# A change to a kernel

A Trainium2 kernel in raw Bass. Each change is traced through the code before it is run; then its result is given, and at the end why.

## The inputs

From the reference program:

~~~python
D_MODEL = 2048
BATCH = 1
SEQ = 256
DEPTH = 1
N_HEADS = 8
HEAD_DIM = 128
ATTN_DIM = N_HEADS * HEAD_DIM
IDX_HEADS = 16
IDX_DIM = 64
TOPK_MAX = 256
Q_BLOCK = 128
NUM_BUCKETS = 32
MAX_DISTANCE = 128
CONV_CH = 1024
CONV_WIDTH = 31
D_FF = 5632
FFN_RES_WEIGHT = 0.5
EPS = 1e-6
IN_SPLITS = (ATTN_DIM,
             ATTN_DIM,
             ATTN_DIM,
             IDX_HEADS * IDX_DIM,
             IDX_DIM,
             IDX_HEADS,
             2 * CONV_CH,
             2 * D_MODEL)
IN_DIM = int(sum(IN_SPLITS))
IN_OFFSETS = tuple(int(o) for o in np.cumsum(IN_SPLITS)[:-1])
kernel_name = "hybrid_dsa_conformer_gated_macaron"
_drawn_inputs = setup_inputs
def setup_inputs(seed: int = 0) -> dict:
    key = jax.random.key(seed)
    ks = iter(jax.random.split(key, 32))
    f32 = jnp.float32
    def w(shape, fan_in):
        return jax.random.normal(next(ks), (DEPTH,) + shape, f32) * fan_in ** -0.5
    def gain(n):
        return 1.0 + 0.05 * jax.random.normal(next(ks), (DEPTH, n), f32)
    def small(n, s=0.02):
        return s * jax.random.normal(next(ks), (DEPTH, n), f32)
    x = jax.random.normal(next(ks), (BATCH, SEQ, D_MODEL), f32)
    rel_bias = 0.5 * jax.random.normal(next(ks), (NUM_BUCKETS, N_HEADS), f32)
    return {
        "x": x,
        "rel_bias": rel_bias,
        "ffn1_pre_g": gain(D_MODEL),
        "ffn1_wg": w((D_MODEL, D_FF), D_MODEL),
        "ffn1_wu": w((D_MODEL, D_FF), D_MODEL),
        "ffn1_wd": w((D_FF, D_MODEL), D_FF),
        "ffn1_post_g": gain(D_MODEL),
        "mix_pre_g": gain(D_MODEL),
        "w_in": w((D_MODEL, IN_DIM), D_MODEL),
        "b_gate": small(2 * D_MODEL, 0.1),
        "w_o": w((ATTN_DIM, D_MODEL), ATTN_DIM),
        "conv_dw": w((CONV_WIDTH, CONV_CH), CONV_WIDTH),
        "conv_dw_b": small(CONV_CH),
        "conv_ln_g": gain(CONV_CH),
        "conv_ln_b": small(CONV_CH),
        "w_pw2": w((CONV_CH, D_MODEL), CONV_CH),
        "w_out": w((D_MODEL, D_MODEL), D_MODEL),
        "mix_post_g": gain(D_MODEL),
        "ffn2_pre_g": gain(D_MODEL),
        "ffn2_wg": w((D_MODEL, D_FF), D_MODEL),
        "ffn2_wu": w((D_MODEL, D_FF), D_MODEL),
        "ffn2_wd": w((D_FF, D_MODEL), D_FF),
        "ffn2_post_g": gain(D_MODEL),
    }
def setup_inputs(seed=0):
    import zlib
    import numpy as np
    out = dict(_drawn_inputs(seed))
    spreads = {}
    factors = {'conv_ln_b': 4.273, 'ffn2_post_g': 3.581}
    for name, (base, spread) in spreads.items():
        noise = np.random.default_rng([zlib.crc32(name.encode()), seed]).standard_normal(out[name].shape)
        drawn = base * np.exp(spread * noise) if base else spread * noise
        out[name] = __import__('jax').numpy.asarray(drawn.astype(out[name].dtype))
    for name, factor in factors.items():
        out[name] = (out[name] * factor).astype(out[name].dtype)
    return out
~~~

## The kernel

This version passes the check below. Parts that the changes do not touch are left out, as marked.

~~~python
import numpy as np
import concourse.bass as bass
from concourse import mybir
from contextlib import ExitStack
P = 128
D = 2048
SEQ = 256
TT = SEQ // P
KT = D // P
FF = 5632
FT = FF // P
CW = 512
EPS = 1e-6
HEADS, HD = 8, 128
IH, IDIM = 16, 64
CONV = 1024
CT = CONV // P
# ... lines 18 to 20 left out
BUCKETS = 32
RING = 4
SK = 2
BLK = D // CW
KB = CW // P
# ... lines 26 to 31 stand in the diff
SPAN = 2 * P + P
RELS = 3 * P - 1
Q_AT, K_AT, V_AT, QI_AT = 0, 1024, 2048, 3072
KI_AT = 4096
GLU_AT = KI_AT + IDIM + IH
GATE_AT = GLU_AT + 2 * CONV
NSMALL = IDIM + IH
UP_CHUNKS = FF // CW
UP_SLABS = 2 * KT // SK
DOWN_SLABS = FT // SK
FFN_LEFT = [2, 2]
FFN_SLABS = UP_CHUNKS * UP_SLABS + BLK * DOWN_SLABS
def mix_chunks():
    plan = [("a0", 8, 0), ("gt0", 8, 1), ("kiwi", 4, None), ("a1", 8, 0), ("gt1", 8, 1)]
# ... lines 46 to 53 left out
    for name, slabs, buf in plan:
        table[name] = (at, slabs, buf, None if buf is None else freed[buf])
        at += slabs
# ... lines 57 to 59 left out
MIX, MIX_END, MIX_FREED = mix_chunks()
# ... lines 61 to 78 left out
DEEP = 2 * RING
UP_LOADS = UP_CHUNKS * UP_SLABS // DEEP
# ... lines 81 to 84 left out
def build(nc, x, rel_bias, f1_wg, f1_wu, f1_wd, f1_post, w_in, b_gate, w_o, conv_dw,
# ... lines 86 to 90 left out
    with ctx:
# ... lines 92 to 110 left out
        act_hi, o_act = sb("act_hi", [P, NH, TT, 2, P], f32r)
        act_lo, _ = sb("act_lo", [P, NH, TT, 2, P], f32r)
        fout, _ = sb("fout", [P, NH, TT, HW], over=o_act)
        raw, _ = sb("raw", [P, RING, SK * CW])
        whi, _ = sb("whi", [P, RING, SK * CW], f32r)
        wlo, _ = sb("wlo", [P, RING, SK * CW], f32r)
# ... lines 117 to 175 left out
        mix_hi, _ = sb("mix_hi", [P, KT, SEQ], f32r, over=o_q)
        mix_lo, _ = sb("mix_lo", [P, KT, SEQ], f32r, over=o_q + KT * SEQ * 4)
# ... lines 178 to 188 left out
        dw_rows, _ = sb("dw_rows", [TAPS, CONV], over=o_gconv)
# ... lines 190 to 200 left out
        def k_tile(operand, kt, t):
            if operand is act_hi or operand is act_lo:
# ... lines 203 to 207 left out
        hi_ready, lo_ready, mm_done = sem("hi_ready"), sem("lo_ready"), sem("mm_done")
        acc_free = [sem("acc_free0"), sem("acc_free1"), sem("acc_free2")]
        x_full = [sem(f"x_full{b}") for b in range(BLK)]
        xt_full = [sem(f"xt_full{h}") for h in range(NH)]
        first_tile = sem("first_tile")
        consts_ready, vec_loaded = sem("consts_ready"), sem("vec_loaded")
        res_ready, act_psum, acthi_ready, actlo_ready = sem("res_ready"), sem("act_psum"), sem("acthi_ready"), sem("actlo_ready")
        squared, tile0_done = sem("squared"), sem("tile0_done")
        ssq_ready, root_asked, root_ready = sem("ssq_ready"), sem("root_asked"), sem("root_ready")
# ... lines 217 to 220 left out
        pair_added = [sem(f"pair_added{i}") for i in range(RING)]
# ... lines 222 to 225 left out
        last_added, gained = sem("last_added"), sem("gained")
# ... lines 227 to 230 left out
        zeros_ready, mixrows_full = sem("zeros_ready"), sem("mixrows_full")
# ... lines 232 to 244 left out
        logit_psum, max_ready, exp_ready, prob_ready, pt_psum, pt_ready, pv_psum, athi_ready, atlo_ready = (
            sem("logit_psum"), sem("max_ready"), sem("exp_ready"), sem("prob_ready"), sem("pt_psum"),
            sem("pt_ready"), sem("pv_psum"), sem("athi_ready"), sem("atlo_ready"))
        bgate_full, gate_ready = [sem("bgate_full0"), sem("bgate_full1")], sem("gate_ready")
# ... lines 249 to 255 stand in the diff
            return res_count(p, h, t)
        PRE = [0, KT, 2 * KT]
        DWB, LNG, LNB = 3 * KT, 3 * KT + CT, 3 * KT + 2 * CT
        NVEC = 3 * KT + 3 * CT
# ... lines 260 to 262 left out
        LAST = [(FFN_SLABS, 1, BLK - 1), (MIX_END, MIX["out3"][2], BLK - 1), (MIX_END + FFN_SLABS, 1, BLK - 1)]
        LAST_ADDS = [(0, 2), (2, 4), (4, 6), (6, 7), (7, 8)]
# ... lines 265 to 277 left out
        def added(f, c, q):
            i = (2 * q + 1) % DEEP // 2
            per_chunk = sum((2 * n + 1) % DEEP // 2 == i for n in SEVEN)
            so_far = sum((2 * n + 1) % DEEP // 2 == i for n in SEVEN if n <= q)
            return pair_added[i], 16 * (per_chunk * SUMMED * f + per_chunk * (c - 1) + so_far)
        def raw_slot(j, deep):
            s = j % DEEP if deep else j % RING
            return (raw[:, s, :] if s < RING else raw_deep[:, s - RING, :]), raw_full[s]
        def loads_in_up(f, c, j):
            before = UP_LOADS * f if j % DEEP >= RING else (MIX_END // RING - UP_LOADS) * f
            return before + UP_SLABS // DEEP * c + j // DEEP + 1
        def loads_behind_up(f, n):
            return n // RING + 1 - UP_LOADS * (f + 1)
        w_up = [(f1_wg, f1_wu), (f2_wg, f2_wu)]
        w_down = [f1_wd, f2_wd]
        def rows(w):
            return w.rearrange("(k p) n -> p k n", p=P)
# ... lines 295 to 298 left out
        def _(sp):
            def load(j, src, slabs_done, kts=SK, width=CW, deep=False):
                if slabs_done is not None:
                    sp.wait_ge(lo_ready, slabs_done)
                dst, full = raw_slot(j, deep)
                sp.dma_start(dst[:, 0:kts * width].rearrange("p (k n) -> p k n", n=width), src).then_inc(full, 16)
            XT_BEFORE = {0: (0, 1), 1: (1, 2), 2: (2, 3), 3: (3, 5), 4: (5, 7), 5: (7, 8)}
            X_BEFORE = [9, 10, 11, 12]
            def load_xt(a, b):
                for h in range(a, b):
                    sp.dma_start(x_t[:, h], x_tiles[:, h]).then_inc(xt_full[h], 16)
            def load_x(b):
                xv = x.rearrange("(t p) n -> p t n", p=P)
                sp.dma_start(res[:, :, b * CW:(b + 1) * CW], xv[:, :, b * CW:(b + 1) * CW]).then_inc(x_full[b], 16)
            def ffn(f):
                base = ffn_base[f]
                def up(it):
                    for j in range(UP_SLABS):
                        if f == 0 and isinstance(it, int):
                            if j in XT_BEFORE:
                                load_xt(*XT_BEFORE[j])
                            if j in X_BEFORE:
                                load_x(X_BEFORE.index(j))
                        w, k = rows(w_up[f][j // (UP_SLABS // 2)]), (j % (UP_SLABS // 2)) * SK
                        if j >= DEEP:
                            done = base + UP_SLABS * it + j - DEEP + 1
                        else:
                            done = base + j - RING + 1 if f and j < RING else None
                        if f and j == RING:
                            sp.wait_ge(mm_done, base)
                        load(j, w[:, k:k + SK, bass.ts(it, CW)], done, deep=True)
                def summed(c, group):
                    for j in range(UP_SLABS):
                        load(j, rows(w_up[f][j % 2])[:, j // 2 * SK:j // 2 * SK + SK, bass.ts(c, CW)],
                             base + UP_SLABS * c + j - DEEP + 1, deep=True)
                up(0)
                summed_chunks(sp.Fori, summed)
                down0 = base + UP_CHUNKS * UP_SLABS
                plan = [(o, q) for q in range(DOWN_SLABS) for o in (0, 1)]
                plan += [(o, q) for q in FRONT for o in (2, 3)] + [(o, q) for o in (2, 3) for q in REST]
                for n, (o, q) in enumerate(plan):
                    load(n, rows(w_down[f])[:, q * SK:(q + 1) * SK, o * CW:(o + 1) * CW],
                         down0 + n - (DEEP if n < RING else RING) + 1)
            def chunk(name, w, col, width=CW, kts=SK):
                n0, slabs, _, _ = MIX[name]
# ... lines 344 to 351 stand in the diff
            for i, col in enumerate((QI_AT, QI_AT + CW, Q_AT, Q_AT + CW, K_AT, K_AT + CW)):
                chunk(f"qk{i}", w_in, col)
            for i in range(2):
                chunk(f"v{i}", w_in, V_AT + i * CW)
            for i in range(BLK):
                chunk(f"gc{i}", w_in, GATE_AT + D + i * CW)
            for i in range(BLK):
                chunk(f"pw{i}", w_pw2, i * CW)
            for i in range(BLK):
                chunk(f"ga{i}", w_in, GATE_AT + i * CW)
                chunk(f"wo{i}", w_o, i * CW)
            chunk("out0", w_out, 0)
            for j in range(2 * KT // SK):
                load(j, rows(w_out)[:, j // 2 * SK:j // 2 * SK + SK, bass.ts(1 + j % 2, CW)], MIX["out1"][0] + j - RING + 1)
            chunk("out3", w_out, (BLK - 1) * CW)
            ffn(1)
# ... lines 368 to 374 stand in the diff
        def _(pool):
            nc.gpsimd.memset(ident[:], 0.0).then_inc(zeros_ready, 1)
            nc.gpsimd.memset(mean_w[:], 1.0 / CONV)
            pool.wait_ge(zeros_ready, 1)
            nc.gpsimd.affine_select(out=ident[:], in_=ident[:], compare_op=ALU.not_equal, fill=1.0, base=0,
# ... lines 380 to 382 left out
            def root(n, t):
                pool.wait_ge(root_asked, n)
                nc.gpsimd.tensor_tensor(t, t, minus_half[:].to_broadcast([P, t.shape[-1]]), ALU.pow).then_inc(root_ready, 1)
# ... lines 386 to 389 left out
            def pair_sums(f):
                def one(c, group):
                    for q in SEVEN:
                        slab, full = raw_slot(2 * q + 1, True)
                        pool.wait_ge(full, 16 * loads_in_up(f, c, 2 * q + 1))
                        pool.dma_start(slab[:, 0:CW], rows(w_up[f][1])[:, 2 * q + 1, bass.ts(c, CW)],
# ... lines 396 to 401 left out
            pool.wait_ge(mm_done, FFN_SLABS)
            nc.gpsimd.memset(conv_in[:, :, 0:PAD], 0.0)
            nc.gpsimd.memset(ki_pad[:], 0.0).then_inc(zeros_ready, 1)
            pool.dma_start(dw_rows[:], conv_dw).then_inc(mixrows_full, 16)
            pool.dma_start(onehot[:, 0:RELS], bucket_rows).then_inc(mixrows_full, 16)
            pool.dma_start(relb[:], rel_bias).then_inc(mixrows_full, 16)
# ... lines 408 to 411 left out
            for h in range(HEADS):
                pool.wait_ge(mm_done, MIX["qk0"][0] + 4 * h)
# ... lines 414 to 418 left out
            def load_bgate(g):
                col = (D if g < BLK else 0) + (g % BLK) * CW
                if g >= 2:
                    _, _, buf, freed = MIX[gates[g - 2]]
                    pool.wait_ge(acc_free[buf], freed + 1)
                pool.dma_start(bgate[:, g % 2, :], b_gate[col:col + CW].rearrange("(o n) -> o n", o=1)
# ... lines 425 to 440 left out
            pool.wait_ge(mm_done, MIX["wo3"][0] + MIX["wo3"][1])
# ... lines 442 to 454 left out
        def _(act):
# ... lines 456 to 458 left out
            def hi(j, done, loads, first=False, kts=SK, width=CW, deep=False):
                src, full = raw_slot(j, deep)
                act.wait_ge(full, 16 * loads)
                if not first:
                    act.wait_ge(mm_done, done)
                elif j == 0:
                    nc.scalar.activation(whi[:, 0, 0:CW], raw[:, 0, 0:CW], ACT.Copy).then_inc(first_tile, 1)
                    nc.scalar.activation(whi[:, 0, CW:SK * CW], raw[:, 0, CW:SK * CW], ACT.Copy).then_inc(hi_ready, 1)
# ... lines 467 to 469 left out
            def act_hi_half(p, h, a=0, b=TT):
                if p == 0:
                    if h == 0:
                        act.wait_ge(vec_loaded, 16)
                    act.wait_ge(xt_full[h], 16)
                else:
                    act.wait_ge(act_psum, psum_count(p, h, b - 1))
                for k in range(2):
                    kt = 2 * h + k
                    src = x_t[:, h, a:b, k, :] if p == 0 else block_tiles(kt % NH, a, b)
                    ins = nc.scalar.activation(act_hi[:, h, a:b, k, :], src, ACT.Copy,
                                               scale=vec[:, PRE[p] + kt:PRE[p] + kt + 1])
                ins.then_inc(acthi_ready, 1)
            def row_squares(p, t):
                if t:
                    act.wait_ge(ssq_ready, TT * p + t)
                elif p == 0:
                    for b in range(BLK):
                        act.wait_ge(x_full[b], 16)
                else:
                    act.wait_ge(res_ready, res_count(p, NH - 1))
                nc.scalar.activation(junk[:], res[:, t, :], ACT.Square,
                                     accum_out=stat[:, TMP + t:TMP + t + 1]).then_inc(ssq_ready, 1)
            def start_phase(p, hi_at):
                if p == 0:
                    for h in range(2):
                        act_hi_half(p, h)
                        hi_at(h)
                    hi_at(2)
                    act_hi_half(p, 2)
                    hi_at(3)
                else:
                    chunk_squares(*LAST[p - 1], 0)
                    hi_at(0)
                    if p == 1:
                        hi_at(1)
                    act_hi_half(p, 0, 0, 1)
                    act_hi_half(p, 1, 0, 1)
                    if p == 1:
                        chunk_squares(*LAST[p - 1], 1)
                        act_hi_half(p, 2, 0, 1)
                        hi_at(2)
                    else:
                        hi_at(1)
                        chunk_squares(*LAST[p - 1], 1)
                        act_hi_half(p, 2, 0, 1)
                        hi_at(2)
                    hi_at(3)
                    for h in range(TILED):
                        act_hi_half(p, h, 1, 2)
                act_hi_half(p, 3)
                hi_at(4)
                act_hi_half(p, 4)
                hi_at(5)
                act_hi_half(p, 5)
                hi_at(6)
                act_hi_half(p, 6)
                hi_at(7)
                act_hi_half(p, 7)
            def chunk_squares(done, buf, o, t):
                src, last = acc[:, buf, t, :], (done, buf, o) in LAST
                if last and LAST.index((done, buf, o)) != 1:
                    act.wait_ge(last_added, TT * (LAST.index((done, buf, o)) // 2) + t + 1)
                    src = comb[:, C12 + t, :]
                elif last and t == 0:
                    act.wait_ge(tile0_done, LAST.index((done, buf, o)) + 1)
                else:
                    act.wait_ge(mm_done, done)
                col = (TT * (buf % 2) + t) * CW
                nc.scalar.activation(junk[:, col:col + CW], src,
                                     ACT.Square, accum_out=fsq[:, t, o:o + 1]).then_inc(squared, 1)
# ... lines 541 to 543 left out
            def ffn(f):
                base, p = ffn_base[f], 2 * f
                def up0():
# ... lines 547 to 557 left out
                    act.wait_ge(mm_done, base + 8)
                    act.wait_ge(root_ready, ROOT_OF_PHASE[p])
# ... lines 560 to 606 left out
                down0 = base + UP_CHUNKS * UP_SLABS
                def hi_at(n):
                    hi(n, down0 + n - RING + 1, loads_behind_up(f, down0 + n))
                def quad(half, n, q):
                    if q in SEVEN_OF[half]:
                        seven = down_seven(f, half, SEVEN_OF[half].index(q))
# ... lines 613 to 636 left out
                for q in range(DOWN_SLABS):
# ... lines 638 to 648 left out
                    for c in CONVERT.get(q, ()):
                        if 2 * c + 1 in DOWN_SEVEN:
                            i = DOWN_SEVEN.index(2 * c + 1)
# ... lines 652 to 675 left out
            def hi_in(name, j, kts=SK, width=CW):
                n = MIX[name][0] + j
                hi(j, n - RING + 1, loads_behind_up(0, n), kts=kts, width=width)
            def span(name, a, b):
                for j in range(a, b):
                    hi_in(name, j)
            def produced(name):
                n0, slabs, buf, _ = MIX[name]
                act.wait_ge(mm_done, n0 + slabs)
                return buf
            def to_nat(name, use):
                buf = produced(name)
                act.wait_ge(tr_psum, use)
                for t in range(TT):
                    ins = nc.scalar.activation(nat[:, t, :], acc[:, buf, t, :], ACT.Copy, scale=stat[:, RSTD + t:RSTD + t + 1])
                ins.then_inc(acc_free[buf], 1)
            def sigmoid_glu(i):
                buf = produced(f"gt{i}")
                if i:
# ... lines 695 to 700 stand in the diff
            def evict_tr(i, dst, src):
                act.wait_ge(tr_psum, i + 1)
                nc.scalar.activation(dst, src, ACT.Copy).then_inc(tr_evicted, 1)
            def half(i):
                return blocks[:, KB * (i % 2):KB * (i % 2) + KB, :]
            def sigmoid_gate(name, t_out):
                _, _, buf, freed = MIX[name]
                act.wait_ge(acc_free[buf], freed + 1)
                nc.scalar.activation(t_out, t_out, ACT.Sigmoid).then_inc(gate_ready, 1)
            def small_out(i):
                act.wait_ge(tr_psum, i + 1)
                for t in range(TT):
                    src = half(i)[:, 0, t * P:t * P + NSMALL]
                    for a in range(2):
                        nc.scalar.activation(ki_pad[:, t, a, IDIM * a:IDIM * (a + 1)], src[:, 0:IDIM], ACT.Copy,
                                             scale=stat[:, RSTD + t:RSTD + t + 1])
# ... lines 717 to 727 stand in the diff
            span("a1", 0, 2)
            evict_tr(0, dwt[:], msc[:, 0, 0:CT * TAPS].rearrange("p (c w) -> p c w", w=TAPS))
            evict_tr(1, rel_rows[:], msc[0:HEADS, 2, 0:RELS])
            span("a1", 2, 4)
            produced("kiwi")
            nc.scalar.activation(small_t[:], kiwi, ACT.Copy).then_inc(kiwi_evicted, 1)
            span("a1", 4, 7)
            act.wait_ge(zeros_ready, 3)
            evict_tr(2, conv_in[:, 0:KB, PAD:PAD + SEQ], half(2))
            span("a1", 7, 8)
            span("gt1", 0, 1)
            small_out(3)
            span("gt1", 1, 8)
            span("qk0", 0, 1)
            evict_tr(4, ki_t[:], half(4)[:, 0:2, :])
            span("qk0", 1, 4)
            sigmoid_glu(1)
            span("qk0", 4, 8)
            span("qk1", 0, 3)
            evict_tr(5, conv_in[:, KB:2 * KB, PAD:PAD + SEQ], half(5))
            span("qk1", 3, 4)
# ... lines 749 to 751 left out
            for i in range(6):
                if i < 5:
                    span(names[i + 1], 4, 8)
                    span(names[i + 2], 0, 2)
                    evict_tr(6 + i, dsts[i][:, KB * (i % 2):KB * (i % 2) + KB, :], half(6 + i))
                    span(names[i + 2], 2, 4)
                    to_nat(names[i + 1], 7 + i)
                else:
                    span("v0", 4, 8)
                    span("v1", 0, 2)
                    evict_tr(6 + i, dsts[i][:, KB:2 * KB, :], half(6 + i))
                    span("v1", 2, 4)
            def to_v(i):
                buf = produced(f"v{i}")
# ... lines 766 to 777 left out
            span("v1", 4, 8)
            span("gc0", 0, 4)
            to_v(1)
            for j in range(4, 8):
                hi_in("gc0", j)
                if j >= 6:
                    relu(j - 6)
            for j in range(8):
                hi_in("gc1", j)
# ... lines 787 to 792 left out
            for j in range(8):
                hi_in("gc2", j)
# ... lines 795 to 810 left out
            for j in range(8):
                hi_in("gc3", j)
# ... lines 813 to 888 left out
        def _(dve):
# ... lines 890 to 899 left out
            roots = [0]
# ... lines 901 to 907 left out
            def last_add(sub, t):
                done, buf, _ = LAST[sub]
                if t == 0:
                    dve.wait_ge(tile0_done, sub + 1)
                else:
                    dve.wait_ge(mm_done, done)
                dve.wait_ge(combined, combined_count(sub // 2, COMBINES, 4))
                nc.vector.tensor_tensor(comb[:, C12 + t, :], comb[:, C12 + t, :], acc[:, buf, t, :], ALU.add).then_inc(last_added, 1)
            def finish(sub, t):
                w = 1.0 if sub == 1 else 0.5
                buf = LAST[sub][1]
                if t == 0:
                    squares_so_far(sub)
                    if sub != 1:
                        last_add(sub, 0)
                        link(gain_tile(sub, buf, BLK - 1, 0))
                dve.wait_ge(squared, TT * BLK * (sub + 1) - TT + t + 1)
                roots[0] += 1
                nc.vector.tensor_scalar(stat[:, RPOST + t:RPOST + t + 1], fsq[:, t, BLK - 1:BLK], stat[:, TMP + t:TMP + t + 1],
                                        1.0 / D / w ** 2, ALU.add, ALU.mult).then_inc(root_asked, 1)
                if t == 0:
                    if sub == 1:
                        link(gain_tile(sub, buf, BLK - 1, t))
                    dve.wait_ge(acc_free[1 - buf], LEFT[sub][1 - buf])
            def last_gain(sub):
                buf = LAST[sub][1]
                gain_tile(sub, buf, BLK - 1, TT - 1).then_inc(acc_free[buf], 1)
                dve.wait_ge(acc_free[buf], LEFT[sub][buf])
            def add_tile(h, t, end):
                r = res[:, t, h * HW:end * HW].rearrange("p (h n) -> p h n", n=HW)
                return nc.vector.scalar_tensor_tensor(out=r, in0=fout[:, h:end, t, :], scalar=stat[:, RPOST + t:RPOST + t + 1],
                                                      in1=r, op0=ALU.mult, op1=ALU.add)
            def add_half(h, a=0, b=TT):
                for t in range(a, b):
                    ins = add_tile(h, t, h + 1)
                ins.then_inc(res_ready, 1)
            def act_lo_half(p, h, a=0, b=TT):
                dve.wait_ge(acthi_ready, half_count(p, h, b - 1))
                for k in range(2):
                    kt = 2 * h + k
                    src = x_t[:, h, a:b, k, :] if p == 0 else block_tiles(kt % NH, a, b)
                    ins = nc.vector.scalar_tensor_tensor(out=act_lo[:, h, a:b, k, :], in0=src,
                                                         scalar=vec[:, PRE[p] + kt:PRE[p] + kt + 1], in1=act_hi[:, h, a:b, k, :],
                                                         op0=ALU.mult, op1=ALU.subtract)
                ins.then_inc(actlo_ready, 1)
            def row_factor(p):
                dve.wait_ge(ssq_ready, TT * (p + 1))
                ask_root(stat[:, RSTD:RSTD + 2], stat[:, TMP:TMP + 2], 1.0 / D, EPS)
                dve.wait_ge(root_ready, roots[0])
            def start_phase(p, lo_at):
                add = add_half if p else lambda h: None
                split = lambda h, a=0, b=TT: act_lo_half(p, h, a, b)
# ... lines 960 to 966 left out
                else:
                    finish(p - 1, 0)
                    dve.wait_ge(root_ready, roots[0])
                    add_tile(0, 0, 2).then_inc(res_ready, 2)
# ... lines 971 to 979 left out
                    dve.wait_ge(root_ready, roots[0])
                    add_tile(0, 1, 2).then_inc(res_ready, 2)
# ... lines 982 to 1003 left out
            def gain_tile(sub, buf, o, t):
# ... lines 1005 to 1007 left out
                else:
                    dve.wait_ge(last_added, TT * (sub // 2) + t + 1)
# ... lines 1010 to 1016 left out
            def ffn(f):
# ... lines 1018 to 1031 left out
                def hidden_of_first():
                    dve.wait_ge(mm_done, base + UP_SLABS)
# ... lines 1034 to 1050 left out
                def weight_sums(seven, loads, j, opens, deep=False):
# ... lines 1052 to 1054 left out
                    for n in j, j + 1:
                        slab, full = raw_slot(n, deep)
# ... lines 1057 to 1064 left out
                def up_weight_sums(c, q, seven, opens):
# ... lines 1066 to 1068 left out
                    for n in 2 * q, 2 * q + 1:
                        slab, full = raw_slot(n, True)
# ... lines 1071 to 1089 left out
                def combine_last(c, group, done):
                    dve.wait_ge(mm_done, done)
# ... lines 1092 to 1140 left out
                def hidden_sums_lo(c):
                    i = DOWN_SEVEN.index(2 * c + 1)
                    dve.wait_ge(asumhi_ready, ASUMS * f + len(SEVEN) + i + 1)
                    nc.vector.tensor_tensor(down_lo[:, i], down_sum[:, i], down_hi[:, i], ALU.subtract).then_inc(asumlo_ready, 1)
                def hidden_lo(c):
                    dve.wait_ge(hhi_ready, UP_CHUNKS * f + c + 1)
                    if 2 * c + 1 in DOWN_SEVEN:
                        dve.wait_ge(asum_ready, ASUMS * f + len(SEVEN) + DOWN_SEVEN.index(2 * c + 1) + 1)
# ... lines 1149 to 1159 left out
                def quad(half, n, q, between=None):
                    if q in SEVEN_OF[half]:
                        seven = down_seven(f, half, SEVEN_OF[half].index(q))
# ... lines 1163 to 1204 left out
                for k in range(len(REST)):
                    lo_at(REST3 + k)
                    if k == 1:
                        dve.wait_ge(mm_done, down0 + REST3)
# ... lines 1209 to 1212 left out
            def lo_in(name, j, kts=SK, width=CW):
                lo(j, MIX[name][0] + j + 1, kts, width)
# ... lines 1215 to 1227 left out
                    ins.then_inc(conv_tap, 1)
                taps[0] = min(taps[0] + n, CT * TAPS)
            def produced(name):
                n0, slabs, buf, _ = MIX[name]
# ... lines 1232 to 1238 stand in the diff
                    ins = nc.vector.tensor_scalar(nat[:, t, :], acc[:, buf, t, :], stat[:, RSTD + t:RSTD + t + 1], None, ALU.mult)
                ins.then_inc(acc_free[buf], 1)
            def glu_mult(i):
                for name in f"gt{i}", f"a{i}":
                    _, _, buf, freed = MIX[name]
                    dve.wait_ge(acc_free[buf], freed + 1)
                nc.vector.tensor_tensor(nat[:], nat[:], sg[:], ALU.mult).then_inc(glu_ready, 1)
            def gate_bias(name, g, dst):
                buf = produced(name)
# ... lines 1248 to 1275 left out
            def attend(k):
# ... lines 1277 to 1288 left out
                if k < HEADS:
# ... lines 1290 to 1295 left out
                    for i, a, n in ((0, 0, SEQ), (1, SEQ, P)):
                        ins = nc.vector.tensor_tensor_reduce(out=lg[:, a:a + n], in0=lg[:, a:a + n], in1=addmask[:, a:a + n],
                                                             scale=1.0, scalar=2 * TAKEN, op0=ALU.add, op1=ALU.max,
                                                             accum_out=stat[:, MX + s + i:MX + s + i + 1])
                    link(ins)
# ... lines 1301 to 1315 stand in the diff
                    glu_mult(0)
            for j in range(8):
                lo_in("gt1", j)
                if j == 4:
                    glu_scale(1)
                if j > 5:
                    conv(4)
            for j in range(8):
                lo_in("qk0", j)
# ... lines 1325 to 1329 left out
            for name in [f"qk{i}" for i in range(1, 6)] + ["v0", "v1"]:
                for j in range(8):
                    lo_in(name, j)
# ... lines 1333 to 1336 left out
            for j in range(8):
                lo_in("gc0", j)
                if j >= 6:
                    add_scores(j - 6)
            for j in range(8):
                lo_in("gc1", j)
# ... lines 1343 to 1352 left out
            for j in range(8):
                lo_in("gc2", j)
# ... lines 1355 to 1370 left out
            for j in range(8):
                lo_in("gc3", j)
# ... lines 1373 to 1381 left out
            def gate_conv(i):
                buf = produced(f"pw{i}")
                dve.wait_ge(gate_ready, i + 1)
                nc.vector.tensor_tensor(gconv[:, i], gconv[:, i], acc[:, buf], ALU.mult).then_inc(acc_free[buf], 1)
            for g in range(24):
                lo_in(f"pw{g // 4}" if g < 16 else "ga0", g % 4 if g < 16 else g - 16)
# ... lines 1388 to 1401 left out
            for i in range(BLK):
                for j in range(4):
                    lo_in(f"wo{i}", j)
                gate_bias(f"ga{i}", BLK + i, sg)
                nxt = f"ga{i + 1}" if i < BLK - 1 else "out0"
                for j in range(8):
                    lo_in(nxt, j)
                    if j == 3:
# ... lines 1410 to 1412 left out
                        dve.wait_ge(acc_free[buf], MIX[f"wo{i}"][3] + 1)
# ... lines 1414 to 1429 left out
            def out_weight_sums(seven, loads, j):
                dve.wait_ge(wsumlo_ready, seven)
                dve.wait_ge(raw_full[j % RING], 16 * loads)
                dve.wait_ge(raw_full[(j + 1) % RING], 16 * loads)
# ... lines 1434 to 1468 left out
            for j in range(8):
                lo_in("out3", j)
                if j == 1:
                    dve.wait_ge(mm_done, MIX["out3"][0])
# ... lines 1473 to 1479 left out
            for t in range(TT):
# ... lines 1481 to 1484 left out
                dve.wait_ge(root_ready, roots[0])
                for a, b in LAST_ADDS if t else [(h, h + 2) for h in range(0, NH, 2)]:
                    add_tile(a, t, b).then_inc(res_ready, 1 if t else 2)
        @block.tensor
        def _(pe):
            def mm(o, a, b, **kw):
                return nc.tensor.matmul(o, a, b, **kw)
            def slab_tile(t, j, ready, buf, hi_, lo_, first, last, kts=SK, width=CW):
                vh, vl = slot_view(whi, j % RING, kts, width), slot_view(wlo, j % RING, kts, width)
                o = acc[:, buf, t, 0:width]
                pe.wait_ge(hi_ready, ready)
                for k in range(kts):
                    mm(o, k_tile(hi_, first + k, t), vh[:, k, :], start=first + k == 0, stop=False)
                    mm(o, k_tile(lo_, first + k, t), vh[:, k, :], start=False, stop=False)
                pe.wait_ge(lo_ready, ready)
                for k in range(kts):
                    ins = mm(o, k_tile(hi_, first + k, t), vl[:, k, :], start=False, stop=first + k == last)
                return ins
            def slab(j, ready, buf, hi_, lo_, first, last, kts=SK, width=CW, opening=False):
                vh, vl = slot_view(whi, j % RING, kts, width), slot_view(wlo, j % RING, kts, width)
                for k in range(kts):
                    kt = first + k
                    o = [acc[:, buf, t, 0:width] for t in range(TT)]
                    if opening and k == 0:
                        pe.wait_ge(first_tile, 1)
                    elif k == opening:
                        pe.wait_ge(hi_ready, ready)
                    for t in range(TT):
                        mm(o[t], k_tile(hi_, kt, t), vh[:, k, :], start=kt == 0, stop=False)
                    for t in range(TT):
                        mm(o[t], k_tile(lo_, kt, t), vh[:, k, :], start=False, stop=False)
                    if k == 0:
                        pe.wait_ge(lo_ready, ready)
                    for t in range(TT):
                        ins = mm(o[t], k_tile(hi_, kt, t), vl[:, k, :], start=False, stop=kt == last)
                ins.then_inc(mm_done, 1)
            def last_slabs(p, args_of):
# ... lines 1522 to 1524 left out
                for j in range(RING):
                    slab_tile(1, *args_of(j)).then_inc(mm_done, 1)
# ... lines 1527 to 1534 left out
            def act_half(p, h, a=0, b=TT):
                pe.wait_ge(res_ready, res_count(p, h, b - 1))
                if h >= BLK:
                    pe.wait_ge(actlo_ready, half_count(p, h - BLK))
                elif a:
                    pe.wait_ge(actlo_ready, half_count(p, h, 0))
                transposed(res[:, :, h * HW:(h + 1) * HW], 2 * h % NH, 2, a, b).then_inc(act_psum, 1)
            def start_phase(p, args_of):
                if p == 0:
                    for j in range(TILED):
                        pe.wait_ge(actlo_ready, half_count(p, j))
                        slab(*args_of(j), opening=j == 0)
                else:
                    act_half(p, 2, 0, 1)
                    for j in range(TILED):
                        if j == TILED - 1:
                            act_half(p, 0, 1, 2)
                            act_half(p, 1, 1, 2)
                        pe.wait_ge(actlo_ready, half_count(p, j, 0))
                        slab_tile(0, *args_of(j))
                    act_half(p, 2, 1, 2)
                    for j in range(TILED):
                        pe.wait_ge(actlo_ready, half_count(p, j, 1))
                        slab_tile(1, *args_of(j)).then_inc(mm_done, 1)
                        if j < 2:
                            act_half(p, 3 + j)
                for j in range(TILED, NH):
                    pe.wait_ge(actlo_ready, half_count(p, j))
                    slab(*args_of(j))
                    if p and j < 6:
                        act_half(p, j + 2)
            def seven_products(seven, ready, g, group, opens, closes, acts, sums, low):
# ... lines 1567 to 1584 left out
                low_pass(m2, a12, b21).then_inc(mm_done, 1)
# ... lines 1586 to 1590 left out
                low_pass(m7, a7, b12q, closes).then_inc(mm_done, 1)
# ... lines 1592 to 1599 left out
            def ffn(f):
# ... lines 1601 to 1646 left out
                def quad(half, n, q):
                    if q in SEVEN_OF[half]:
                        i = SEVEN_OF[half].index(q)
                        acts = [[k_tile(t, 2 * q + k, m) for t in (h_hi, h_lo)] for m, k in ((0, 0), (0, 1), (1, 1))]
                        if q in EXTRA:
                            sums = [t[:, EXTRA.index(q)] for t in (extra_hi, extra_lo)]
                            pe.wait_ge(extra_lo_ready, len(EXTRA) * f + EXTRA.index(q) + 1)
# ... lines 1654 to 1678 left out
                for k, q in enumerate(REST[:-RING]):
                    down_slab(REST3 + k, q, 1)
                def args_of(j):
                    n = REST3 + len(REST) - RING + j
                    return n, down0 + n + 1, 1, h_hi, h_lo, REST[j - RING] * SK, FT - 1
                last_slabs(p + 1, args_of)
            def slabs(name, a, b, hi_=act_hi, lo_=act_lo, kts=SK, width=CW):
                n0, count, buf, freed = MIX[name]
                if a == 0:
                    pe.wait_ge(acc_free[buf], freed)
                def args_of(j):
                    return j, n0 + j + 1, buf, hi_, lo_, j * kts, count * kts - 1, kts, width
                ahead = RING if name == f"out{BLK - 1}" else 0
                for j in range(a, b - ahead):
                    slab(*args_of(j))
                if ahead:
                    pe.wait_ge(combined, OUT_COMBINED + 5)
                    last_slabs(2, lambda j: args_of(count - RING + j))
            def tr(i, emit):
                if i >= 2:
                    pe.wait_ge(tr_evicted, i - 1)
                emit(KB * (i % 2)).then_inc(tr_psum, 1)
            def tr_nat(i):
                tr(i, lambda b0: transposed(nat[:], b0, KB))
            def tr_dw(b0):
# ... lines 1704 to 1706 left out
            def tr_rel(b0):
# ... lines 1708 to 1750 left out
                    mm(o[:, P:SEQ], v_n[:, 1, h * HD:(h + 1) * HD], p_t[:, h % 2, SEQ:SPAN], start=False,
                       stop=True).then_inc(pv_psum, 1)
            pe.wait_ge(consts_ready, 1)
            for _ in range(WARM):
# ... lines 1755 to 1766 stand in the diff
                vh, vl = slot_view(whi, j, 4, NSMALL), slot_view(wlo, j, 4, NSMALL)
                for k in range(4):
                    kt, o = 4 * j + k, kiwi.rearrange("m (t n) -> m t n", n=P)
                    th, tl = act_hi[:, kt // 2, :, kt % 2, :], act_lo[:, kt // 2, :, kt % 2, :]
                    mm(o, vh[:, k, :], th, start=kt == 0, stop=False)
                    mm(o, vh[:, k, :], tl, start=False, stop=False)
                    ins = mm(o, vl[:, k, :], th, start=False, stop=kt == KT - 1)
                ins.then_inc(mm_done, 1)
            slabs("a1", 0, 3)
# ... lines 1776 to 1778 left out
            slabs("a1", 3, 5)
            tr(3, tr_small)
            slabs("a1", 5, 8)
            slabs("gt1", 0, 5)
            tr(4, tr_ki)
            slabs("gt1", 5, 8)
            slabs("qk0", 0, 7)
            pe.wait_ge(glu_ready, 2)
            tr_nat(5)
            slabs("qk0", 7, 8)
            names = [f"qk{i}" for i in range(6)] + ["v0", "v1"]
            for i in range(6):
                slabs(names[i + 1], 0, 5)
                pe.wait_ge(acc_free[MIX[names[i]][2]], MIX[names[i]][3] + 1)
                tr_nat(6 + i)
                slabs(names[i + 1], 5, 8)
            slabs("v1", 0, 8)
            for j in range(8):
                slabs("gc0", j, j + 1)
# ... lines 1798 to 1801 left out
            for j in range(8):
                slabs("gc1", j, j + 1)
# ... lines 1804 to 1806 left out
            slabs("gc2", 0, 1)
            dots(14)
            slabs("gc2", 1, 2)
            dots(15)
            slabs("gc2", 2, 8)
            slabs("gc3", 0, 8)
            attend(0)
            pe.wait_ge(convlo_ready, 1)
            for g in range(24):
                if g < 16:
                    slabs(f"pw{g // 4}", g % 4, g % 4 + 1, conv_hi, conv_lo)
                else:
                    slabs("ga0", g - 16, g - 15)
# ... lines 1820 to 1822 left out
            for i in range(BLK):
                slabs(f"wo{i}", 0, 4, attn_hi, attn_lo)
                for j in range(8):
                    if i < BLK - 1:
                        slabs(f"ga{i + 1}", j, j + 1)
                    else:
                        if j == 6:
                            pe.wait_ge(mixlo_ready, BLK)
                        slabs("out0", j, j + 1, mix_hi, mix_lo)
# ... lines 1832 to 1836 left out
            n0 = MIX["out1"][0]
            for q in range(KT // SK):
                if q in OUT_SEVEN:
                    i = OUT_SEVEN.index(q)
                    if i == 0:
                        pe.wait_ge(acc_free[0], MIX["out0"][3] + 1)
                        pe.wait_ge(acc_free[1], MIX["out3"][3])
                    pe.wait_ge(outlo_ready, i + 1)
                    acts = [[k_tile(t, 2 * q + k, m) for t in (mix_hi, mix_lo)] for m, k in ((0, 0), (0, 1), (1, 1))]
                    seven_products(OUT_SUMMED + i, n0 + 2 * q + 1, 2 * q % RING, 1, i == 0, i == len(OUT_SEVEN) - 1,
                                   acts, [out_hi[:, i], out_lo[:, i]], out_wsum_lo)
                else:
                    for j in 2 * q, 2 * q + 1:
                        slab(j, n0 + j + 1, 2 + j % 2, mix_hi, mix_lo, SK * q, KT - 1)
            pe.wait_ge(combined, OUT_COMBINED + 4)
            slabs("out3", 0, 8, mix_hi, mix_lo)
            ffn(1)
_INS = ["x", "rel_bias", "ffn1_wg", "ffn1_wu", "ffn1_wd", "ffn1_post_g", "w_in",
# ... lines 1855 to 1857 left out
def x_tiles(x):
    return np.ascontiguousarray(x.reshape(TT, P, NH, 2, P).transpose(4, 2, 0, 3, 1))
# ... lines 1860 to 1888 left out
~~~

## The check

Each version is built for the chip and then run in the instruction-level simulator with its race detector on. The run must end, and the outputs must be finite and agree with the reference within bounds. A version can fail by a data race, a semaphore race, a deadlock, NaN or inf, wrong values, a read of memory that it has not written, or a refusal by the build. The simulator fills memory that was never written with NaN and refuses most reads of bytes that still belong to an earlier tile.

## Change 1, to the kernel above

~~~diff
--- before.py
+++ after.py
@@ -26,6 +26,7 @@
 NH = 2 * BLK
 HW = CW // 2
 TILED = 3
+TILED_OF = [0, 2, TILED]
 WARM = 13
 MASKED = -1.0e30
 TAKEN = -3.0e30
@@ -249,7 +250,8 @@
         mixed_ready, mixed_psum, mixhi_ready, mixlo_ready = sem("mixed_ready"), sem("mixed_psum"), sem("mixhi_ready"), sem("mixlo_ready")
         ROOT_OF_PHASE = [1, 2 + TT, 3 + 2 * TT]
         def res_count(p, h, t=TT - 1):
-            return (NH + TILED) * (p - 1) + (TILED * t + h + 1 if h < TILED else TILED + h + 1)
+            n = TILED_OF[p]
+            return (NH + TILED_OF[1]) * (p // 2) + (n * t + h + 1 if h < n else n + h + 1)
         def half_count(p, h, t=TT - 1):
             return h + 1 if p == 0 else NH + res_count(p, h, t)
         def psum_count(p, h, t=TT - 1):
@@ -344,8 +346,9 @@
                 for j in range(slabs):
                     load(j, rows(w)[:, j * kts:(j + 1) * kts, col:col + width], n0 + j - RING + 1, kts, width)
             ffn(0)
-            chunk("a0", w_in, GLU_AT)
-            chunk("gt0", w_in, GLU_AT + CONV)
+            for j in range(UP_SLABS):
+                col = GLU_AT + CONV * (j % 2)
+                load(j, rows(w_in)[:, j // 2 * SK:j // 2 * SK + SK, col:col + CW], MIX["a0"][0] + j - RING + 1)
             chunk("kiwi", w_in, KI_AT, NSMALL, 4)
             chunk("a1", w_in, GLU_AT + CW)
             chunk("gt1", w_in, GLU_AT + CONV + CW)
@@ -368,7 +371,7 @@
             ov = out.rearrange("(t p) n -> p t n", p=P)
             stores = [(0, 0, 4), (0, 4, 8)] + [(1, *halves) for halves in LAST_ADDS]
             for t, a, b in stores:
-                sp.wait_ge(res_ready, 2 * (NH + TILED) + (b if t == 0 else NH + 1 + LAST_ADDS.index((a, b))))
+                sp.wait_ge(res_ready, 2 * NH + sum(TILED_OF) + (b if t == 0 else NH + 1 + LAST_ADDS.index((a, b))))
                 sp.dma_start(ov[:, t, a * HW:b * HW], res[:, t, a * HW:b * HW]).then_inc(stored, 16)
             sp.wait_ge(stored, 16 * len(stores))
         @block.gpsimd
@@ -695,6 +698,7 @@
                     act.wait_ge(glu_ready, 1)
                 else:
                     act.wait_ge(zeros_ready, 3)
+                    act.wait_ge(root_ready, ROOT_OF_PHASE[1])
                 for t in range(TT):
                     ins = nc.scalar.activation(sg[:, t, :], acc[:, buf, t, :], ACT.Sigmoid, scale=stat[:, RSTD + t:RSTD + t + 1])
                 ins.then_inc(acc_free[buf], 1)
@@ -717,11 +721,26 @@
                     ins = nc.scalar.activation(small[:, t, :], src, ACT.Copy, scale=stat[:, RSTD + t:RSTD + t + 1])
                 ins.then_inc(tr_evicted, 1)
             ffn(0)
-            start_phase(1, lambda j: hi_in("a0", j))
-            for t in range(TT):
-                hi_in("gt0", t)
-                row_squares(1, t)
-            span("gt0", TT, 8)
+            chunk_squares(*LAST[0], 0)
+            hi_in("a0", 0)
+            hi_in("a0", 1)
+            act_hi_half(1, 0, 0, 1)
+            act_hi_half(1, 1, 0, 1)
+            chunk_squares(*LAST[0], 1)
+            hi_in("a0", 2)
+            hi_in("a0", 3)
+            act_hi_half(1, 0, 1, 2)
+            act_hi_half(1, 1, 1, 2)
+            act_hi_half(1, 2)
+            span("a0", 4, 6)
+            act_hi_half(1, 3)
+            span("a0", 6, 8)
+            for h in range(4, NH):
+                hi_in("a0", 2 * h)
+                act_hi_half(1, h)
+                hi_in("a0", 2 * h + 1)
+                if h >= 6:
+                    row_squares(1, h - 6)
             for j in range(4):
                 hi_in("kiwi", j, 4, NSMALL)
             sigmoid_glu(0)
@@ -1232,7 +1251,7 @@
                 dve.wait_ge(mm_done, n0 + slabs)
                 return buf
             def glu_scale(i):
-                buf = produced(f"a{i}")
+                buf = produced(f"a{i}") if i else produced("gt0") - 1
                 if i:
                     dve.wait_ge(tr_psum, 3)
                 for t in range(TT):
@@ -1301,15 +1320,44 @@
                     nc.vector.tensor_scalar(stat[:, NMX + s:NMX + s + 2], stat[:, MX + s:MX + s + 2], -1.0, None,
                                             ALU.mult).then_inc(max_ready, 1)
             ffn(0)
-            start_phase(1, lambda j: lo_in("a0", j))
-            for j in range(8):
-                lo_in("gt0", j)
-                if j == 1:
-                    row_factor(1)
-                if j == 4:
-                    glu_scale(0)
+            def split(h, a=0, b=TT):
+                act_lo_half(1, h, a, b)
+            finish(0, 0)
+            dve.wait_ge(root_ready, roots[0])
+            add_tile(0, 0, 2).then_inc(res_ready, 2)
+            lo_in("a0", 0)
+            split(0, 0, 1)
+            split(1, 0, 1)
+            last_add(0, 1)
+            lo_in("a0", 1)
+            finish(0, 1)
+            lo_in("a0", 2)
+            dve.wait_ge(root_ready, roots[0])
+            add_tile(0, 1, 2).then_inc(res_ready, 2)
+            lo_in("a0", 3)
+            split(0, 1, 2)
+            split(1, 1, 2)
+            add_half(2)
+            add_half(3)
+            split(2)
+            last_gain(0)
+            lo_in("a0", 4)
+            add_half(4)
+            lo_in("a0", 5)
+            split(3)
+            lo_in("a0", 6)
+            add_half(5)
+            lo_in("a0", 7)
+            for h in range(4, NH):
+                lo_in("a0", 2 * h)
+                if h < 6:
+                    add_half(h + 2)
+                split(h)
+                lo_in("a0", 2 * h + 1)
+            row_factor(1)
             for j in range(4):
                 lo_in("kiwi", j, 4, NSMALL)
+            glu_scale(0)
             for j in range(8):
                 lo_in("a1", j)
                 if j == 1:
@@ -1755,12 +1803,31 @@
                 mm(msc[:, 3, 0:P], ident[:], ident[:], start=True, stop=True)
             ffn(0)
             pe.wait_ge(acc_free[0], MIX["a0"][3])
-            start_phase(1, lambda j: (j, MIX["a0"][0] + j + 1, 0, act_hi, act_lo, j * SK, KT - 1))
-            slabs("gt0", 0, 5)
-            pe.wait_ge(mixrows_full, 48)
-            tr(0, tr_dw)
-            tr(1, tr_rel)
-            slabs("gt0", 5, 8)
+            def opening_args(j):
+                return j, MIX["a0"][0] + j + 1, j % 2, act_hi, act_lo, j // 2 * SK, KT - 1
+            for t in range(TT):
+                for j in range(RING):
+                    if t == 0 and j == RING - 1:
+                        act_half(1, 0, 1, 2)
+                        act_half(1, 1, 1, 2)
+                    pe.wait_ge(actlo_ready, half_count(1, j // 2, t))
+                    if j == 1:
+                        pe.wait_ge(last_added, t + 1)
+                    ins = slab_tile(t, *opening_args(j))
+                    if t:
+                        ins.then_inc(mm_done, 1)
+                        if j in (1, 2):
+                            act_half(1, 1 + j)
+            for h in range(RING // 2, NH):
+                pe.wait_ge(actlo_ready, half_count(1, h))
+                slab(*opening_args(2 * h))
+                slab(*opening_args(2 * h + 1))
+                if h < 6:
+                    act_half(1, h + 2)
+                if h == 6:
+                    pe.wait_ge(mixrows_full, 48)
+                    tr(0, tr_dw)
+                    tr(1, tr_rel)
             n0 = MIX["kiwi"][0]
             for j in range(4):
                 pe.wait_ge(lo_ready, n0 + j + 1)
~~~

### Trace

1. Hunks in order.
- `TILED_OF = [0, 2, TILED]`: halves tiled per phase.
- `res_count`: numbering of `res_ready`, and through it `half_count`, which adds NH.
- SP: 16 loads alternate the a0 and gt0 columns, ring slots `j % 4`, `raw_full`, `lo_ready`.
- SP stores: base count of `res_ready`.
- ACT `sigmoid_glu(0)`: extra wait on `root_ready`.
- ACT opening: order of hi, `act_hi_half`, squares.
- DVE `glu_scale(0)`: waits for gt0, reads buffer 0.
- DVE opening: order of lo, adds, splits, `last_gain`; `glu_scale(0)` now after kiwi.
- PE opening: slabs alternate acc buffers 0 and 1, waits on `last_added`, transposes, `tr(0)` and `tr(1)` moved.

2. Counts. Phase 1 has n=2: `2*t + h + 1` gives 1,2 for tile 0 and 3,4 for tile 1; h=2..7 give 5..10. Phase 2 starts at `(8+2)*1` = 10 and takes 11, ending at 21. The stores use `2 * NH + sum(TILED_OF)` = 16+5 = 21. DVE increments: `add_tile(0, 0, 2)` by 2, `add_tile(0, 1, 2)` by 2, then `add_half` 2,3,4,5,6,7: 10 in all, in numbering order. Splits run 0t0, 1t0, 0t1, 1t1, 2..7, also 10 in that order; `act_hi_half` on ACT has the same order. Index 3 of `TILED_OF` would be out of range if `last_slabs(3, ...)` called `act_half`; that body is left out, though `PRE` and `ROOT_OF_PHASE` also have only three entries.

3. Are all transposes issued in that order on PE? The halves 0t0 and 1t0 must come from the left-out end of `last_slabs`: the old `start_phase` began with `act_half(p, 2, 0, 1)` and later gave 0t1 and 1t1, so the first two halves were already issued there. The new code issues 0t1, 1t1 before t=0 j=3; h=2 after t=1 j=1; h=3 after j=2; h=4..7 after the pairs h=2..5. That is 3..10, consistent.

4. Slab data. `col = GLU_AT + CONV * (j % 2)` with rows `j // 2 * SK`: j=0 is a0 rows 0,1; j=1 gt0 rows 0,1; j=15 gt0 rows 14,15. PE `opening_args(15)` gives buffer 1, first 14, last 15, and start holds only at kt=0. Positions a0+j cover the old 8+8, so kiwi keeps its position and slots.

5. Does buffer 1 get overwritten while the FFN's last block is still there? `LAST[0]` has buffer 1. Its PSUM reader is `last_add`, `... acc[:, buf, t, :], ALU.add).then_inc(last_added, 1)`. `chunk_squares` for index 0 reads `comb[:, C12 + t, :]`, and `gain_tile` waits on `last_added` (its source line is left out). PE waits `last_added, t + 1` before the first gt0 write of each tile. While `last_add(0, 1)` may run, PE writes only tile 0 of buffer 1: `[128, 512]` fp32 is one 2 KiB bank per tile, so the banks differ. The Trainium skill's PSUM page makes bank times quadrant the unit of collision, so this holds. The `acc_free[1]` wait dropped from PE is replaced by this one. Buffer 0 still has `pe.wait_ge(acc_free[0], MIX["a0"][3])`.

6. Deadlock, first trips. DVE `finish(0, 0)` gives `last_added` 1; ACT squares it; root; `res_ready` 2. ACT does hi 0, hi 1, halves 0t0 and 1t0. DVE does lo 0, both splits, `last_add(0, 1)`, lo 1; ACT's second squares then run, and `finish(0, 1)` gets its 8 squares. ACT hi 2, hi 3; DVE lo 2, add (4), lo 3. PE j=0..2 need lo 0..2 and `actlo` 9, 10, all available; 0t1 needs `res_ready` 3 and `actlo` 9, available. DVE's split 0t1 then proceeds after ACT.

7. Middle trips. PE at t=1 j=1 has increments to a0+2, then `act_half(1, 2)` needs `res_ready` 5, given by DVE before `split(2)`. ACT waits for that transpose and only then does hi 4 (needs a0+1) and hi 5 (a0+2). `act_hi_half(1, 3)` needs the transpose after j=2; hi 6 needs a0+3, hi 7 a0+4, which t=1 reaches with slabs 0..3. DVE: `split(2)`, `last_gain`, lo 4, add 4, lo 5, `split(3)`, lo 6, add 5, lo 7. PE h=2 uses lo 4,5, then transposes 4 with `res_ready` 7; h=3 uses lo 6,7, then 5 with `res_ready` 8. No cycle.

8. Last trips. For h=4..7 ACT's hi 2h needs a0+2h-3, its half needs the transpose after slabs 2h-3, and hi 2h+1 needs a0+2h-2. At h=7: a0+11, transpose 7 issued after slab 11, then a0+12. PE h=6 issues slabs 12, 13 then stops only at `mixrows_full`, whose DMAs the pool issues after `mm_done` FFN_SLABS. `row_squares(1, 0)` needs `res_ready` 10, reached by `add_half(7)` in DVE trip h=5. The ring slots are safe: tile-0 passes do not increment, so `mm_done` means both tiles have read whi and wlo.

9. `fout` lies over `act_hi`. Half h of each has the same bytes, [TT, 256] fp32. Does ACT write before the add reads? `act_hi_half` waits `act_psum`, whose transpose waits `res_ready` for the same half and tiles. `last_gain(0)` writes halves 6,7 of tile 1 and waits its own `acc_free` before `add_half(6)`; those halves of `act_hi` come later. Safe.

10. `tr_dw` and `tr_rel` now come before the slabs of h=7. The evictions read `msc[:, 0]` and `msc[.., 2]`; if the transposed blocks share these banks (declarations left out), bank 0 would hold h=4 and bank 2 h=6. PE at h=6 has waited `actlo` for half 6, so ACT and DVE have finished with both; half 7 would be in another bank. The wait that closes it is `pe.wait_ge(actlo_ready, half_count(1, h))`.

11. RSTD. `row_factor(1)` asks root 4 after both `ssq_ready` and waits for it; `glu_scale(0)` follows on DVE. ACT waits `ROOT_OF_PHASE[1]` = 4 before the sigmoid. `row_squares` overwrites TMP only after `res_ready` 10, after DVE's use of TMP in `finish`. `junk` likewise: the squares were counted by DVE before that.

12. GLU. `produced("gt0") - 1` waits all 16 slabs and yields buffer 0. PE needs `acc_free[0]` only at a1, after kiwi; DVE needs only kiwi's his before it, so `glu_scale(0)` is reachable. `acc_free[1]`: `last_gain` precedes the sigmoid's increment through the split chain.

13. Weighing: no fault found in printed lines. The riskiest new access is gt0's early write into buffer 1, closed by `pe.wait_ge(last_added, t + 1)`. What is left is the unseen ends of `last_slabs` and `gain_tile`. The forecast is a pass.

Verdict before the run: it passes the check (chance of passing: 86 in 100).

### Result

The version passed the check. It also gave the right result on a Trainium2 chip.

## Why change 1 passed

A near version failed with a data race:

~~~text
RaceCondition: Single-core race (core 0)
READ(stat_53) without proper synchronization with prior op WRITE(stat_53) which is Pool instruction #59, but this READ is only synchronized with Pool instructions through #55.
Prior Instruction I-1678 :  PL TensorTensor wait:S[root_asked]>=4 out=[dt.float32@stat_53_set:[[56, 128], [1, 2]]] in=[dt.float32@stat_53_set:[[56, 128], [1, 2]], dt.float32@minus_half_54_set:[[1, 128], [0, 2]]] op=AluOpType.pow  update:S[root_ready]++1
[cut]
~~~

From that version to this one:

~~~diff
--- before.py
+++ after.py
@@ -699,4 +699,5 @@
                 else:
                     act.wait_ge(zeros_ready, 3)
+                    act.wait_ge(root_ready, ROOT_OF_PHASE[1])
                 for t in range(TT):
                     ins = nc.scalar.activation(sg[:, t, :], acc[:, buf, t, :], ACT.Sigmoid, scale=stat[:, RSTD + t:RSTD + t + 1])
~~~

The delicate place is ACT's first read of phase 1's `RSTD`. `sigmoid_glu(0)` scales by `stat[:, RSTD + t:RSTD + t + 1]`, which Pool writes in `root`, asked by `row_factor(1)`. In the kernel before the change, DVE called `row_factor(1)` at gt0's `j == 1` and waited for `root_ready`, then made gt0's remaining lo slabs. PE waited for those, so ACT's wait for gt0's `mm_done` carried the root's completion.

Now `row_factor(1)` follows the last `lo_in("a0", 2 * h + 1)`. Neither gt0's `mm_done` nor the kiwi `hi_in` waits, which reach only the a0 start plus 16, imply the root. The line that restores the order is `act.wait_ge(root_ready, ROOT_OF_PHASE[1])`, with value 2 + TT = 4.

The near version lacks exactly that line. Its message names Pool's pow with `wait:S[root_asked]>=4` writing two columns of `stat`, and a READ synchronised only through Pool #55, not #59. The reader is not printed, but this ACT wait is the only line that differs, and the sigmoid is the first `RSTD` read behind it.

The rule is from the Trainium skill's overview: engines run in parallel and synchronise only through semaphores. The message shows the checker enforcing it.

The trace in hindsight. The forecast was right. Step 11 decided it: it pairs `row_factor(1)`, root 4, with ACT's `ROOT_OF_PHASE[1]` wait. The count holds: one root in phase 0, two from `finish`, one from `row_factor`. It did not say what had ordered this read before the change, and step 13 ranked the buffer 1 write as riskier. 

Steps 2, 3, 5 and 10 rested partly on left-out lines: the end of `last_slabs`, part of `gain_tile`, and the PSUM declarations. The pass settles these for the simulator: the transposes, the bank reuse by `tr(0)` and `tr(1)`, and the range of `TILED_OF`. The chip gave the right result in its own run.

To carry over. When a wait on a computed statistic is moved later in one engine's stream, check every other engine that reads the statistic: it may have been ordered only through work that used to follow that wait, and then needs its own wait.
